# A change to a kernel

A Trainium2 kernel in raw Bass. Each change is traced through the code before it is run; then its result is given, and at the end why.

## The inputs

From the reference program:

~~~python
D_MODEL = 1024
BATCH = 1
SEQ = 2048
DEPTH = 1
DEC_BATCH = 8
DEC_SEQ = 8
PAST_LEN = 8192
PAGE_SIZE = 128
A_HEADS = 8
A_HEAD_DIM = 64
D_A = A_HEADS * A_HEAD_DIM
Q_BLOCK = 128
FORGET_BIAS = 3.0
B_HEADS = 4
B_KEY_DIM = 64
B_VAL_DIM = 128
D_BK = B_HEADS * B_KEY_DIM
D_B = B_HEADS * B_VAL_DIM
GLA_LOW_RANK = 16
GLA_TAU = 16.0
GLA_CHUNK = 64
D_C = D_MODEL // 2
CONV_W = 3
N_BRANCH = 3
EPS = 1e-6
SPLIT_SIZES = (D_A, D_A, D_A, A_HEADS, D_A,
               D_BK, D_BK, D_B, GLA_LOW_RANK, D_B,
               D_C, D_C, D_C, D_C,
               N_BRANCH * D_MODEL)
N_IN = sum(SPLIT_SIZES)
kernel_name = 'hybrid_fox_gla_shortconv_decode_step'
_drawn_inputs = setup_inputs
def setup_inputs(seed: int = 0) -> dict:
    key = jax.random.key(seed)
    ks = jax.random.split(key, 24)
    f32 = jnp.float32
    n_pages = PAST_LEN // PAGE_SIZE
    n_used = DEC_BATCH * n_pages
    n_pool = (n_used * 5) // 4
    def nrm(k, shape, s):
        return jax.random.normal(k, shape, f32) * s
    x_prompt = nrm(ks[0], (BATCH, SEQ, D_MODEL), 1.0)
    x_sample = nrm(ks[1], (DEC_BATCH, DEC_SEQ, D_MODEL), 1.0)
    cache_k = nrm(ks[2], (DEPTH, n_pool, PAGE_SIZE, A_HEADS, A_HEAD_DIM), 1.0)
    cache_v = nrm(ks[3], (DEPTH, n_pool, PAGE_SIZE, A_HEADS, A_HEAD_DIM), 1.0)
    cache_logf = jax.nn.log_sigmoid(FORGET_BIAS + nrm(ks[4], (DEPTH, n_pool, PAGE_SIZE, A_HEADS), 1.0))
    state_gla = nrm(ks[5], (DEPTH, DEC_BATCH, B_HEADS, B_KEY_DIM, B_VAL_DIM), 0.5)
    state_conv = nrm(ks[6], (DEPTH, DEC_BATCH, CONV_W - 1, D_C), 1.0)
    page_table = jax.random.permutation(ks[7], n_pool)[:n_used].reshape(DEC_BATCH, n_pages).astype(jnp.int32)
    g_norm = 1.0 + nrm(ks[8], (DEPTH, D_MODEL), 0.05)
    w_in = nrm(ks[9], (DEPTH, D_MODEL, N_IN), D_MODEL ** -0.5)
    b_forget = FORGET_BIAS + nrm(ks[10], (DEPTH, A_HEADS), 0.1)
    w_gla_up = nrm(ks[11], (DEPTH, GLA_LOW_RANK, D_BK), GLA_LOW_RANK ** -0.5)
    b_gla = nrm(ks[12], (DEPTH, D_BK), 0.01)
    g_gla = 1.0 + nrm(ks[13], (DEPTH, D_B), 0.05)
    conv_w = nrm(ks[14], (DEPTH, CONV_W, D_C), CONV_W ** -0.5)
    w_branch_a = nrm(ks[15], (DEPTH, D_A, D_MODEL), D_A ** -0.5)
    w_branch_b = nrm(ks[16], (DEPTH, D_B, D_MODEL), D_B ** -0.5)
    w_branch_c = nrm(ks[17], (DEPTH, D_C, D_MODEL), D_C ** -0.5)
    w_out = nrm(ks[18], (DEPTH, D_MODEL, D_MODEL), D_MODEL ** -0.5)
    g_final = 1.0 + nrm(ks[19], (D_MODEL,), 0.05)
    return {'x_prompt': x_prompt, 'x_sample': x_sample,
            'cache_k': cache_k, 'cache_v': cache_v, 'cache_logf': cache_logf,
            'state_gla': state_gla, 'state_conv': state_conv, 'page_table': page_table,
            'g_norm': g_norm, 'w_in': w_in, 'b_forget': b_forget, 'w_gla_up': w_gla_up,
            'b_gla': b_gla, 'g_gla': g_gla, 'conv_w': conv_w, 'w_branch_a': w_branch_a,
            'w_branch_b': w_branch_b, 'w_branch_c': w_branch_c, 'w_out': w_out, 'g_final': g_final}
def setup_inputs(seed=0):
    import zlib
    import numpy as np
    out = dict(_drawn_inputs(seed))
    spreads = {}
    factors = {'cache_logf': 5.088, 'b_gla': 8.0, 'g_gla': 3.897}
    for name, (base, spread) in spreads.items():
        noise = np.random.default_rng([zlib.crc32(name.encode()), seed]).standard_normal(out[name].shape)
        drawn = base * np.exp(spread * noise) if base else spread * noise
        out[name] = __import__('jax').numpy.asarray(drawn.astype(out[name].dtype))
    for name, factor in factors.items():
        out[name] = (out[name] * factor).astype(out[name].dtype)
    return out
~~~

## The kernel

This version passes the check below. Parts that the changes do not touch are left out, as marked.

~~~python
from contextlib import ExitStack
import concourse.bass as bass
from concourse import mybir
from concourse.alu_op_type import AluOpType as ALU
ACT = mybir.ActivationFunctionType
AX = mybir.AxisListType
F32 = mybir.dt.float32
F32R = mybir.dt.float32r
BF16 = mybir.dt.bfloat16
I32 = mybir.dt.int32
P = 128
D_MODEL = 1024
KC = D_MODEL // P
SEQ, DEC_BATCH, DEC_SEQ = 2048, 8, 8
PAST_LEN, PAGE = 8192, 128
# ... lines 16 to 18 left out
HEADS, HEAD_DIM = 8, 64
D_A = HEADS * HEAD_DIM
B_HEADS, B_KEY, B_VAL = 4, 64, 128
D_BK, D_B = B_HEADS * B_KEY, B_HEADS * B_VAL
# ... lines 23 to 27 left out
PROMPT_TILES = SEQ // P
TILES = PROMPT_TILES + 1
ROWS = TILES * P
BLK = 512
Z_QA, Z_KA, Z_VA, Z_GA, Z_QKB, Z_VB, Z_GB, Z_XC, Z_BC, Z_CC, Z_GC, Z_MG = range(12)
N_BLOCKS = Z_MG + 3 * D_MODEL // BLK
TABLES = "natural_log_exp_and_others"
TAIL = HEADS + LOW_RANK
# ... lines 36 to 47 left out
    def sem(self, name):
        self.used.append(self.nc.alloc_semaphore(f"{self.phase}_{name}"))
        return self.used[-1]
# ... lines 51 to 57 left out
        self.ident = m.sb("ident", [P, P])
# ... lines 59 to 63 left out
        self.decay = m.sb("decay", [P, 2, PROMPT_TILES, HEADS])
# ... lines 65 to 103 left out
def wait_from(eng, sem, count):
    if not isinstance(count, int) or count > 0:
        eng.wait_ge(sem, count)
def project(nc, arena, x_all, g_norm, w_main, w_tail, z, tail_t, kv_out, g_gla, conv_w, state_conv, ext_prompt, ext_sample,
            conv_prompt, conv_sample, y_c, w_up, b_gla, state_gla, o_gla, gla_prompt, gla_sample, b_forget, logf, logf_prompt,
            logf_sample):
    GROUPS = [range(0, 9), range(9, TILES)]
    TAIL_TILES = [[range(0, 3), range(3, 6), range(6, 9)], [range(9, 13), range(13, 17)]]
    ORDER = [Z_QKB, Z_VB, "tail", Z_XC, Z_CC, Z_BC, Z_GC, Z_GA, Z_GB, Z_QA, Z_KA, Z_VA] + list(range(Z_MG, N_BLOCKS))
    HT = len(GROUPS[0])
    W_RING, RAW, Z_RING, PS_RING = 9, arena.W_RAW, 4, 3
    HALO = CONV_W - 1
    LAST = TILES - 1
# ... lines 117 to 144 left out
    CONV_STEPS = 2 * CONV_W - 1
    PAIRS = B_HEADS // 2
# ... lines 147 to 152 left out
    for c, at in enumerate(BASE):
# ... lines 154 to 159 left out
    KW = B_KEY
    with ExitStack() as stack:
        m = Pool(nc, stack, "prj")
        ident, gain, taps, cu, x_in, w_raw = arena.ident, arena.gain, arena.taps, arena.cu, arena.x_in, arena.w_raw
# ... lines 164 to 199 left out
        o_sb = m.sb("o_sb", [P, D_B])
# ... lines 201 to 210 left out
        t_ps = m.ps("t_ps", [P, 2, BLK])
# ... lines 212 to 219 left out
        x_ready, turned = m.sem("x_ready"), m.sem("turned")
# ... lines 221 to 543 left out
            def split(s):
                act.wait_ge(w_loaded[s % RAW], 16 * (s // RAW + 1))
                if s >= W_RING:
                    wait_slice_free(act, *SLICES[s - W_RING])
                act.copy(w_hi[:, s % W_RING, 0:columns(s)], w_raw[:, s % RAW, 0:columns(s)]).then_inc(whi_ready, 1)
# ... lines 549 to 658 left out
        def _(dve):
# ... lines 660 to 668 left out
            def split(s):
                dve.wait_ge(whi_ready, s + 1)
                dve.tensor_tensor(w_lo[:, s % W_RING, 0:columns(s)], w_raw[:, s % RAW, 0:columns(s)],
                                  w_hi[:, s % W_RING, 0:columns(s)].bitcast(F32), ALU.subtract).then_inc(wlo_ready, 1)
# ... lines 673 to 711 left out
            def gla(c, step):
# ... lines 713 to 751 left out
                elif step == 9:
                    dve.wait_ge(expb_ready, c + 1)
                    wait_from(dve, o_done, c)
                    for hh in range(2):
                        last = dve.tensor_tensor(q_in[half(hh), :, hh, :], q_bd[half(hh), :, hh, :], exp_b[half(hh)], ALU.mult)
# ... lines 757 to 783 left out
            def forget(step):
# ... lines 785 to 791 left out
                elif step == 4:
                    lf, before = arena.fg_lf, arena.fg_before
                    dve.wait_ge(fg_step, 2)
                    dve.wait_ge(fg_exp, 3)
                    dve.tensor_tensor(lf[:].rearrange("p t h -> p (t h)"), arena.fg_low[:], arena.fg_soft[:], ALU.subtract).then_inc(fg_step, 1)
# ... lines 797 to 801 left out
                elif step == 6:
                    hi, lo = (arena.decay[:, n].rearrange("p t h -> p (t h)") for n in range(2))
                    dve.wait_ge(fg_summed, 1)
                    dve.tensor_scalar(arena.fg_neg[:], t_ps[:, 1, 0:FP], -1.0, None, ALU.mult).then_inc(fg_step, 1)
# ... lines 806 to 808 left out
                    dve.tensor_tensor(lo, arena.fg_neg[:], hi, ALU.subtract).then_inc(fg_step, 1)
# ... lines 810 to 822 left out
            for u in range(len(UNITS)):
                g, b, t = UNITS[u]
                first, last = (g == 0 and b == ORDER[0]), (g == 0 and b == ORDER[-1])
# ... lines 826 to 846 left out
        def _(pe):
            pe.wait_ge(ident_ready, 1)
            def turn(t):
                pe.wait_ge(x_ready, t + 1)
                if t >= 1:
                    pe.wait_ge(lo_ready, t)
                for k in range(KC):
                    mm = pe.transpose(t_ps[:, k // 4, (k % 4) * P:(k % 4 + 1) * P],
                                      x_in[:, t % 2, k * P:(k + 1) * P], ident[:])
                mm.then_inc(turned, 1)
# ... lines 857 to 871 left out
            def tail_unit(u):
                g, b, i = UNITS[u]
                s = SLICE_OF[g, b, 0]
                tiles = slice(slot_of(TAIL_TILES[g][i][0]), slot_of(TAIL_TILES[g][i][-1]) + 1)
# ... lines 876 to 878 left out
                for k in range(KC):
                    at = slice(k * TAIL, (k + 1) * TAIL)
# ... lines 881 to 948 left out
            def forget(step):
                if step == 2:
                    pe.wait_ge(fg_loaded, 48)
                    pe.wait_ge(lo_ready, TILES)
                    for t in range(TILES):
                        src = arena.fg_logits_t[:, t * P:(t + 1) * P] if t < PROMPT_TILES else arena.fg_logits_s[:]
# ... lines 955 to 965 left out
            for u in range(len(UNITS)):
                g, b, t = UNITS[u]
                first, last = (g == 0 and b == ORDER[0]), (g == 0 and b == ORDER[-1])
# ... lines 969 to 983 left out
def attend_prompt(nc, arena, z, y_a, cache_logf, cache_k, page_table, decay_past):
    T = PROMPT_TILES
    AUG = HEAD_DIM + 3
    QG = 4
    GROUPS = T // QG
    NEG = -1.0e30
    MAX_UNITS = [[(i, c) for i in range(QG * g, QG * (g + 1)) for c in range(g + 1)] for g in range(GROUPS)]
    MAX_OF = {u: n for n, u in enumerate(u for us in MAX_UNITS for u in us)}
    FIN = [(g, j) for g in range(GROUPS) for j in range(QG * (g + 1))]
# ... lines 993 to 1001 stand in the diff
        own_k, own_q = m.sb("k_aug", [P, 2, T, AUG]), m.sb("q_aug", [P, 2, T, AUG + 3])
        own_v = m.sb("v_raw", [P, 2, T, HEAD_DIM])
        v_hi = m.sb("v_hi", [P, 2, T, HEAD_DIM + 1], F32R)
        v_lo = m.sb("v_lo", [P, 2, T, HEAD_DIM], F32R)
        decay = arena.decay
        kA = m.sb("kA", [P, 2, SEQ], F32R)
        qA = m.sb("qA", [P, 2, SEQ], F32R)
        kB = m.sb("kB", [P, 2, SEQ], F32R)
        qB = m.sb("qB", [P, 2, SEQ], F32R)
# ... lines 1011 to 1013 left out
        o_sb = m.sb("o_sb", [P, 2, BLK])
# ... lines 1015 to 1017 left out
        ident = arena.ident
# ... lines 1019 to 1027 left out
        d_hi = m.sb("d_hi", [P, HEADS, PAGE], F32R)
        later = m.sb("later", [P, P])
        max_ps = m.ps("max_ps", [P, 2, BLK])
# ... lines 1031 to 1037 stand in the diff
        turned, max_turned = m.sem("turned"), m.sem("max_turned")
        k_high, q_high, max_set = m.sem("k_high"), m.sem("q_high"), m.sem("max_set")
        k_low, q_low = m.sem("k_low"), m.sem("q_low")
# ... lines 1041 to 1048 left out
        o_ready = m.sem("o_ready")
        stored = m.sem("stored")
        later_made, gathered, past_stored = m.sem("later_made"), m.sem("gathered"), m.sem("past_stored")
# ... lines 1052 to 1058 stand in the diff
        def k_of(h):
            return arena.k_first[:, h] if h < 2 else own_k[:, h % 2]
        def q_of(h):
            return arena.q_first[:, h] if h < 2 else own_q[:, h % 2]
        def v_of(h):
            return arena.v_first[:, h] if h < 2 else own_v[:, h % 2]
        def slot_of(h):
            return h if h < 2 else 2 + h % 2
        def loads_of(h):
# ... lines 1068 to 1087 stand in the diff
                        per = 3 if g == 0 else 2
                        units = MAX_UNITS[g + 1][per * j:per * (j + 1)]
                        for u in units:
                            do.maximum(h, u)
# ... lines 1092 to 1119 stand in the diff
                pages = slice(group * P, (group + 1) * P)
                sp.wait_ge(past_step, 3 * group + 3)
                sp.dma_start(decay_past[pages, 0:HEADS], d_hi[:].bitcast(F32)).then_inc(past_stored, 16)
                sp.dma_start(decay_past[pages, HEADS:2 * HEADS], cum[:]).then_inc(past_stored, 16)
            def load(h):
# ... lines 1125 to 1131 stand in the diff
            def store(pair, tiles, ready):
                sp.wait_ge(o_ready, pair * (2 * GROUPS) + ready)
                dst = y_a[0:SEQ, pair * P:(pair + 1) * P].rearrange("(t p) c -> p t c", p=P)
                sp.dma_start(dst[:, tiles], out[:, tiles]).then_inc(stored, 16)
            def begin_sample():
                flat = page_table.rearrange("n p -> (n p)")
# ... lines 1138 to 1144 stand in the diff
                    sp.dma_start(arena.pairs[:, :, part], src.unsqueeze(0)).then_inc(arena.table_loaded, 16)
                for i, b in enumerate((Z_QA, Z_KA, Z_VA)):
# ... lines 1147 to 1149 left out
                for g in range(ring):
                    pages = page_numbers(nc, arena.table[0:1, bass.ds(g * CHUNK_PAGES, CHUNK_PAGES)], k_view.shape[0])
                    for j in range(CHUNK_PAGES):
                        src = k_view[bass.ds(pages[j], 1)].rearrange("a k x -> (a k) x")
                        sp.dma_start(arena.k_raw[:, g, j], src).then_inc(arena.k_loaded[g], 16)
# ... lines 1155 to 1158 left out
            for pair in range(HEADS // 2):
# ... lines 1160 to 1164 left out
                if pair == HEADS // 2 - 1:
                    begin_sample()
                    for g in range(GROUPS):
                        store(pair, slice(QG * g, QG * (g + 1)), GROUPS + g + 1)
                else:
                    store(pair, slice(0, T), 2 * GROUPS)
            sp.wait_ge(stored, 16 * (HEADS // 2 - 1 + GROUPS))
# ... lines 1172 to 1183 stand in the diff
            pool.wait_ge(consts, FIRST_CONSTS + 3)
            pool.affine_select(out=ident_b[:], in_=ident_b[:], compare_op=ALU.not_equal, fill=1.0, base=0,
                               pattern=[[-1, P]], channel_multiplier=1).then_inc(consts, 1)
            pool.affine_select(out=after_b[:], in_=zero_b[:], compare_op=ALU.is_ge, fill=NEG, base=0,
                               pattern=[[-1, P]], channel_multiplier=1).then_inc(consts, 1)
            pool.affine_select(out=before_b[:], in_=zero_b[:], compare_op=ALU.is_ge, fill=NEG, base=0,
                               pattern=[[1, P]], channel_multiplier=-1).then_inc(consts, 1)
            pool.memset(later[:], 1.0).then_inc(consts, 1)
            pool.wait_ge(consts, CONSTS - 2)
            pool.affine_select(out=later[:], in_=later[:], compare_op=ALU.is_gt, fill=0.0, base=0,
                               pattern=[[-1, P]], channel_multiplier=1).then_inc(consts, 1)
            pool.wait_ge(consts, CONSTS - 1)
            by_seq = later[:].rearrange("p (s n) -> p s n", s=IN_GROUP)
            pool.affine_select(out=by_seq, in_=by_seq, compare_op=ALU.is_ge, fill=0.0, base=N_PAGES - 1,
                               pattern=[[N_PAGES, IN_GROUP], [0, N_PAGES]], channel_multiplier=-1).then_inc(consts, 1)
# ... lines 1199 to 1213 stand in the diff
                    if pair >= 1 and g == 0 and j == 0:
                        gather(pair)
                def weigh(self, s):
                    _, w = width(*FIN[s % N_FIN])
                    pool.wait_ge(phi_ready, s + 1)
                    wait_from(pool, pv_done, s + 1 - P_RING)
                    pool.tensor_tensor(p_lo[:, s % P_RING, 0:w], probs[:, s % P_RING, 0:w], p_hi[:, s % P_RING, 0:w].bitcast(F32),
                                       ALU.subtract).then_inc(plo_ready, 1)
            all_steps(GpSimdPart())
        @block.scalar
        def _(act):
            act.preload_act_table_set(TABLES)
            def high(s):
                _, w = width(*FIN[s % N_FIN])
                act.wait_ge(exp_done, s + 1)
# ... lines 1229 to 1245 stand in the diff
                    act.copy(qA[HEAD_DIM:AUG, h % 2, at], t_ps[HEAD_DIM:AUG, 1, :]).then_inc(max_set, 1)
                def score(self, s):
                    _, w = width(*FIN[s % N_FIN])
                    act.wait_ge(st_done, s + 1)
                    wait_from(act, plo_ready, s + 1 - P_RING)
                    act.activation(probs[:, s % P_RING, 0:w], st_ps[:, s % 2, 0:w], ACT.Exp).then_inc(exp_done, 1)
                    if s >= 1:
# ... lines 1253 to 1274 stand in the diff
                        dve.wait_ge(turned, (h - 1) * TURNS)
# ... lines 1276 to 1327 stand in the diff
                    i, c = u
                    n = MAX_OF[u]
                    dve.wait_ge(scored, h * N_MAX + (n + 1))
                    dve.tensor_reduce(part_max[:, i, c:c + 1], max_ps[:, n % 2, 0:min(BLK, (i + 1) * P - c * BLK)],
                                      AX.X, ALU.max).then_inc(reduced, 1)
                def negate(self, h, g):
                    tiles = slice(QG * g, QG * (g + 1))
                    dve.wait_ge(reduced, h * N_MAX + (MAX_OF[MAX_UNITS[g][-1]] + 1))
                    if h >= 2 and g == 0:
                        dve.wait_ge(q_loaded[slot_of(h)], loads_of(h))
                    dve.tensor_reduce(q_of(h)[:, tiles, AUG + 2], part_max[:, tiles, 0:g + 1], AX.X, ALU.max,
                                      negate=True).then_inc(max_ready, 1)
                def turn_back(self, h, g):
                    n = h * GROUPS + g
                    dve.wait_ge(o_back, n + 1)
                    o = o_ps[:, n % 2].rearrange("p (t c) -> p t c", t=QG)
                    dve.reciprocal(rden[:, n % 2], o[:, :, HEAD_DIM]).then_inc(norm, 1)
                    dve.wait_ge(norm, n + 1)
                    if g == 0 and h % 2 == 0:
                        wait_from(dve, stored, h // 2 * 16)
                    dst = out[:, QG * g:QG * (g + 1), h % 2 * HEAD_DIM:(h % 2 + 1) * HEAD_DIM]
                    dve.tensor_tensor(dst, o[:, :, 0:HEAD_DIM],
                                      rden[:, n % 2].unsqueeze(2).broadcast_to([P, QG, HEAD_DIM]), ALU.mult).then_inc(o_ready, 1)
            all_steps(VectorPart())
        @block.tensor
        def _(pe):
# ... lines 1354 to 1387 stand in the diff
                    for t in range(QG):
                        mm = pe.transpose(t_ps[0:AUG, 1, t * P:(t + 1) * P], src[:, QG * g + t, :], ident[:])
                    mm.then_inc(max_turned, 1)
                def maximum(self, h, u):
# ... lines 1392 to 1400 stand in the diff
                    diag = c * BLK + w == end
                    o = max_ps[:, n % 2, 0:w]
                    mm = pe.matmul(o, qA[:, h % 2, i * P:end], kA[:, h % 2, c * BLK:c * BLK + w], start=True, stop=not diag)
                    if diag:
                        mm = pe.matmul(o[:, w - P:w], ident_b[:], after_b[:], start=False, stop=True)
                    mm.then_inc(scored, 1)
                def score(self, s):
                    h, n = divmod(s, N_FIN)
                    hh = h % 2
                    g, j = FIN[n]
# ... lines 1411 to 1418 stand in the diff
                    pe.matmul(st_ps[:, s % 2, 0:w], kA[:, hh, j * P:(j + 1) * P], qA[:, hh, q0:q0 + w],
                              start=True, stop=False)
                    mm = pe.matmul(st_ps[:, s % 2, 0:w], kB[:, hh, j * P:(j + 1) * P], qB[:, hh, q0:q0 + w],
# ... lines 1422 to 1425 left out
                def weigh(self, s):
                    h, n = divmod(s, N_FIN)
                    hh = h % 2
                    g, j = FIN[n]
# ... lines 1430 to 1436 stand in the diff
                    hi, lo = p_hi[:, s % P_RING, 0:w], p_lo[:, s % P_RING, 0:w]
                    pe.matmul(o[0:HEAD_DIM + 1], v_hi[:, hh, j], hi, start=(j == 0), stop=False, skip_group_check=True)
                    pe.matmul(o[0:HEAD_DIM], v_lo[:, hh, j], hi, start=False, stop=False, skip_group_check=True)
                    pe.matmul(o[0:HEAD_DIM + 1], v_hi[:, hh, j], lo, start=False, stop=(n + 1 in FIN_END),
                              skip_group_check=True).then_inc(pv_done, 1)
                def turn_back(self, h, g):
                    n = h * GROUPS + g
                    pe.wait_ge(o_taken, n + 1)
                    for t in range(QG):
                        mm = pe.transpose(o_ps[:, n % 2, t * P:(t + 1) * P], o_sb[:, n % 2, t * P:(t + 1) * P], ident[:])
                    mm.then_inc(o_back, 1)
            all_steps(TensorPart())
def attend_sample(nc, arena, z, cache_k, cache_v, logf, decay_past, y_a, o_gla, branch_a):
    CP = CHUNK_PAGES
    CK = CP * PAGE
    PAIRS = HEADS // 2
    R = HEADS * DEC_SEQ
# ... lines 1454 to 1460 left out
    with ExitStack() as stack:
        m = Pool(nc, stack, "sa")
        table, pairs, k_raw, tok, ident = arena.table, arena.pairs, arena.k_raw, arena.tok, arena.ident
# ... lines 1464 to 1466 left out
        v_hi = m.sb("v_hi", [P, 2, CP, D_A], F32R)
        v_lo = m.sb("v_lo", [P, 2, CP, D_A], F32R)
# ... lines 1469 to 1497 left out
        o_sb = m.sb("o_sb", [R, D_A])
# ... lines 1499 to 1507 left out
        t_ps = m.ps("t_ps", [P, 2, BLK])
# ... lines 1509 to 1521 left out
        turned, khi_ready, klo_ready = m.sem("turned"), m.sem("khi_ready"), m.sem("klo_ready")
# ... lines 1523 to 1529 left out
        vhi_ready, vlo_ready, weighed, kept = m.sem("vhi_ready"), m.sem("vlo_ready"), m.sem("weighed"), m.sem("kept")
# ... lines 1531 to 1544 left out
        def q_of(n):
            return q_both[:, n % 2]
        @block.sync
        def _(sp):
# ... lines 1549 to 1558 left out
            def page(at, j, dst, view, sem):
                sp.dma_start(dst[:, j], view[bass.ds(at, 1)].rearrange("a k x -> (a k) x")).then_inc(sem, 16)
            def load_k(g, slot, pages):
                for j in range(CP):
                    sp.wait_ge(turned, (g - RING) * CP + (j + 1))
                    page(pages[j], j, k_raw[:, slot], k_view, k_loaded[slot])
            def load_v(w, slot, pages, first=False):
                for j in range(CP):
                    if not first and j % (CP // 2) == 0:
                        sp.wait_ge(vlo_ready, (w - RING) * 2 + (1 if j == 0 else 2))
# ... lines 1569 to 1584 left out
            sp.wait_ge(turned, G * CP)
# ... lines 1586 to 1592 left out
        def _(pool):
# ... lines 1594 to 1618 left out
            def place(n):
# ... lines 1620 to 1622 left out
                if n >= 2:
                    pool.wait_ge(scored, (n - 1) * CHUNKS)
                    pool.wait_ge(new_scored, n - 1)
                    pool.wait_ge(vlo_ready, 2 * ((n - 1) * CHUNKS + 2))
                toks = slice(n * DEC_SEQ, (n + 1) * DEC_SEQ)
                for hh in range(2):
                    part = slice(hh * HEAD_DIM, (hh + 1) * HEAD_DIM)
                    for c0, src in ((0, qT_hi), (R, qT_lo)):
                        at = c0 + hh * DEC_SEQ
# ... lines 1632 to 1634 left out
            def low_values(w):
                pool.wait_ge(vhi_ready, w + 1)
                for half in range(2):
                    at = slice(half * (CP // 2), (half + 1) * (CP // 2))
# ... lines 1639 to 1648 left out
        def _(act):
            act.preload_act_table_set(TABLES)
            def load_d(g):
                if is_chunk(g):
                    src = decay_past[g * CP:(g + 1) * CP].rearrange("j h k -> h j k")
# ... lines 1654 to 1667 left out
            def take(g):
                act.wait_ge(added, g + 1)
                wait_from(act, exp_done, g // 2 - 1)
                act.copy(scores[rows(g % 2), g // 2 % 2, 0:CK], s_ps[0:R, g % 2]).then_inc(taken, 1)
# ... lines 1672 to 1892 left out
            def turn(g, j):
                if j == 0:
                    pe.wait_ge(k_loaded[g % RING], 16 * CP * (g // RING + 1))
                wait_from(pe, klo_ready, g * CP + (j - 1))
                for pair in range(PAIRS):
                    mm = pe.transpose(t_ps[:, j % 2, pair * PAGE:(pair + 1) * PAGE], k_raw[:, g % RING, j, pair * P:(pair + 1) * P], ident[:])
                mm.then_inc(turned, 1)
# ... lines 1900 to 1994 left out
def merge_and_project(nc, arena, z, y_a, o_gla, y_c, x_all, branches, w_out, g_final, y_prompt, y_sample):
    CH = D_A // P
    NB = 3
    NH = D_MODEL // BLK
    UNITS = [(t, i) for t in range(TILES) for i in range(NB)]
    LAST = TILES - 1
# ... lines 2001 to 2004 left out
    with ExitStack() as stack:
        m = Pool(nc, stack, "mo")
        ident, in_a, in_b, mg, raw, mt0 = arena.ident, arena.in_a, arena.in_b, arena.mg, arena.raw, arena.mt0
# ... lines 2008 to 2013 left out
        with ExitStack() as first:
            w = first.enter_context(nc.sbuf_tensor("mo_w", [P, NB, CH, 2, D_MODEL], F32R))
            in_c = first.enter_context(nc.sbuf_tensor("mo_in_c", [P, BLK], F32))
# ... lines 2017 to 2023 left out
        t_ps = m.ps("t_ps", [P, 2, CH, P])
# ... lines 2025 to 2036 left out
        y_ready, turned = m.sem("y_ready"), m.sem("turned")
# ... lines 2038 to 2145 left out
            def split(s):
                act.wait_ge(w_loaded[s], 16)
                act.copy(w[:, s // CH, s % CH, 0], stage_of(s)).then_inc(whi_ready, 1)
# ... lines 2149 to 2213 left out
            def split(s):
                dve.wait_ge(whi_ready, s + 1)
                dve.tensor_tensor(w[:, s // CH, s % CH, 1], stage_of(s), w[:, s // CH, s % CH, 0].bitcast(F32),
                                  ALU.subtract).then_inc(wlo_ready, 1)
# ... lines 2218 to 2287 left out
            def turn(u):
                t, i = UNITS[u]
                if i < 2:
                    pe.wait_ge(y_ready, 2 * t + i + 1)
                else:
                    pe.wait_ge(c_loaded, 16 * (t + 1))
                wait_from(pe, lo_ready, u - 1)
                src = in_a[:, t % 2, 0] if i == 0 else in_b[:, t % 2, 0] if i == 1 else in_c[:]
                for k in range(CH):
                    mm = pe.transpose(t_ps[:, u % 2, k], src[:, k * P:(k + 1) * P], ident[:])
                mm.then_inc(turned, 1)
# ... lines 2299 to 2383 left out
    out.update(x_all=x_all, w_main=main, w_tail=w_tail)
# ... lines 2385 to 2409 left out
~~~

## The check

Each version is built for the chip and then run in the instruction-level simulator with its race detector on. The run must end, and the outputs must be finite and agree with the reference within bounds. A version can fail by a data race, a semaphore race, a deadlock, NaN or inf, wrong values, a read of memory that it has not written, or a refusal by the build. The simulator fills memory that was never written with NaN and refuses most reads of bytes that still belong to an earlier tile.

## Change 1, to the kernel above

~~~diff
--- before.py
+++ after.py
@@ -993,9 +993,12 @@
     N_MAX, N_FIN = len(MAX_OF), len(FIN)
     STEPS = HEADS * N_FIN
     FIN_END = [sum(QG * (x + 1) for x in range(g + 1)) for g in range(GROUPS)]
-    LAG, BACK = 4, 2
+    LAG, TAKE, BACK = 4, 1, 2
+    TURN_ORDER = [x for c in range(GROUPS) for x in ((0, c), (1, c))]
+    TURN_AT = {(2, 4): 0, (2, 6): 1, (2, 8): 2, (2, 10): 3, (3, 0): 4, (3, 2): 5, (3, 4): 6, (3, 6): 7}
+    MAX_TURN_AT = {(0, 3): 1, (1, 7): 2, (2, 10): 3, (3, 14): 0}
     P_RING = 6
-    TURNS = 2 * GROUPS
+    TURNS = len(TURN_ORDER)
     IN_GROUP = P // N_PAGES
     with ExitStack() as stack:
         m = Pool(nc, stack, "pa")
@@ -1031,7 +1034,8 @@
         st_ps = m.ps("st_ps", [P, 2, BLK])
         o_ps = m.ps("o_ps", [P, 2, BLK])
         t_ps = m.ps("t_ps", [P, 2, BLK])
-        consts, padded, filled = m.sem("consts"), m.sem("padded"), m.sem("filled")
+        consts, k_padded, q_padded, filled = m.sem("consts"), m.sem("k_padded"), m.sem("q_padded"), m.sem("filled")
+        o_padded, first_b = m.sem("o_padded"), m.sem("first_b")
         k_loaded, q_loaded, v_loaded = (arena.kqv_loaded[n] + m.sems(x, 2) for n, x in enumerate(("k_loaded", "q_loaded", "v_loaded")))
         vhi_ready, vlo_ready = m.sem("vhi_ready"), m.sem("vlo_ready")
         decay_set = m.sem("decay_set")
@@ -1052,7 +1056,8 @@
         scanned, whole_ready, later_summed = m.sem("scanned"), m.sem("whole_ready"), m.sem("later_summed")
         rest_ready, past_step = m.sem("rest_ready"), m.sem("past_step")
         block = stack.enter_context(nc.Block())
-        FIRST_CONSTS, CONSTS = 4, 13
+        FIRST_CONSTS, MASKS, CONSTS = 4, 10, 13
+        B_LOW, B_HIGH = (slice(0, HEAD_DIM), slice(HEAD_DIM, P)), (slice(HEAD_DIM, P), slice(0, HEAD_DIM))
         def width(g, j):
             first = max(0, j - QG * g)
             return first, (QG - first) * P
@@ -1068,20 +1073,23 @@
             return 16 if h < 2 else 16 * (h // 2)
         def all_steps(do):
             do.split(0)
+            do.split_low(0, 0)
+            do.split_low(0, 1)
             do.decay(0)
-            for c in range(TURNS):
-                do.turn(0, c)
+            for n in range(4):
+                do.turn(0, n)
             for u in MAX_UNITS[0]:
                 do.maximum(0, u)
             do.negate(0, 0)
             do.turn_max(0, 0)
-            ends = {}
             for s in range(STEPS + LAG + BACK):
                 h, n = divmod(s, N_FIN)
                 if s < STEPS:
                     g, j = FIN[n]
                     last = h == HEADS - 1
                     do.score(s)
+                    if h == 0 and g == 0:
+                        do.turn(0, 4 + j)
                     if h % 2 == 0:
                         do.past(h // 2, g, j)
                     if g < GROUPS - 1:
@@ -1092,28 +1100,28 @@
                         if units and units[-1] == MAX_UNITS[g + 1][-1]:
                             do.negate(h, g + 1)
                     if not last:
-                        if g == 1 and j == 4:
+                        if (g, j) == (1, 4):
                             do.split(h + 1)
-                        if g == 2 and j == 7:
+                        if g == 2 and j in (0, 2):
+                            do.split_low(h + 1, j // 2)
+                        if (g, j) == (2, 3):
                             do.decay(h + 1)
-                        if g == 2 and j >= 8:
-                            do.turn(h + 1, j - 8)
-                        if g == 3 and j < 8 and j % 2 == 1:
-                            do.turn(h + 1, GROUPS + j // 2)
-                        if g == 3 and 9 <= j < 9 + QG:
-                            do.maximum(h + 1, MAX_UNITS[0][j - 9])
-                            if j == 8 + QG:
+                        if (g, j) in TURN_AT:
+                            do.turn(h + 1, TURN_AT[g, j])
+                        if g == 3 and 8 <= j < 8 + QG:
+                            do.maximum(h + 1, MAX_UNITS[0][j - 8])
+                            if j == 7 + QG:
                                 do.negate(h + 1, 0)
+                    if (g, j) in MAX_TURN_AT and (g < GROUPS - 1 or not last):
+                        do.turn_max(h if g < GROUPS - 1 else h + 1, MAX_TURN_AT[g, j])
                 if LAG <= s < STEPS + LAG:
                     do.weigh(s - LAG)
-                if s < STEPS:
-                    if j == QG * (g + 1) - 1 and (g < GROUPS - 1 or not last):
-                        do.turn_max(*((h, g + 1) if g < GROUPS - 1 else (h + 1, 0)))
-                done = s - LAG - BACK
-                if done >= 0 and done % N_FIN + 1 in FIN_END:
-                    do.turn_back(done // N_FIN, FIN_END.index(done % N_FIN + 1))
+                for do_it, done in ((do.take, s - LAG - TAKE), (do.turn_back, s - LAG - BACK)):
+                    if 0 <= done < STEPS and done % N_FIN + 1 in FIN_END:
+                        do_it(done // N_FIN, FIN_END.index(done % N_FIN + 1))
         class Part:
-            past = decay = turn = turn_max = maximum = negate = score = weigh = turn_back = split = lambda self, *where: None
+            past = decay = turn = turn_max = maximum = negate = lambda self, *where: None
+            score = weigh = take = turn_back = split = split_low = past
         @block.sync
         def _(sp):
             def store_past(group):
@@ -1125,7 +1133,7 @@
                 if h >= 4:
                     sp.wait_ge(turned, (h - 1) * TURNS)
                     sp.wait_ge(max_turned, (h - 1) * GROUPS)
-                    sp.wait_ge(vlo_ready, h - 1)
+                    sp.wait_ge(vlo_ready, 2 * (h - 1))
                 for b, dst, done in ((Z_KA, k_of(h), k_loaded), (Z_QA, q_of(h), q_loaded), (Z_VA, v_of(h), v_loaded)):
                     src = z[b, 0:SEQ, h * HEAD_DIM:(h + 1) * HEAD_DIM].rearrange("(t p) c -> p t c", p=P)
                     sp.dma_start(dst[:, :, 0:HEAD_DIM], src).then_inc(done[slot_of(h)], 16)
@@ -1138,7 +1146,7 @@
                 ring, chunks = arena.RING, DEC_BATCH * CHUNKS
                 sp.wait_ge(turned, 2 * TURNS)
                 sp.wait_ge(max_turned, 2 * GROUPS)
-                sp.wait_ge(vlo_ready, 2)
+                sp.wait_ge(vlo_ready, 4)
                 sp.dma_start(arena.table[:], flat.unsqueeze(0)).then_inc(arena.table_loaded, 16)
                 for part, first in enumerate((ring, ring - 2)):
                     src = flat[first * CHUNK_PAGES:(first + chunks - ring) * CHUNK_PAGES].rearrange("(c j) -> c j", j=CHUNK_PAGES)
@@ -1172,12 +1180,17 @@
             sp.wait_ge(past_stored, 16 + 32 * (HEADS // 2))
         @block.gpsimd
         def _(pool):
+            def pad(x, hh):
+                pool.memset(x[HEAD_DIM:P, hh].bitcast(F32), 0.0).then_inc(q_padded, 1)
             def ones_of(k, q, done):
                 pool.memset(k[:, :, :, HEAD_DIM + 2:HEAD_DIM + 3], 1.0).then_inc(done, 1)
                 pool.memset(q[:, :, :, HEAD_DIM:HEAD_DIM + 2], float(HEAD_DIM) ** 0.5).then_inc(done, 1)
                 pool.memset(q[:, :, :, HEAD_DIM + 2:HEAD_DIM + 3], 0.0).then_inc(done, 1)
                 pool.memset(q[:, :, :, AUG:AUG + 2], 1.0).then_inc(done, 1)
             ones_of(arena.k_first, arena.q_first, consts)
+            pool.wait_ge(consts, FIRST_CONSTS)
+            pad(qA, 0)
+            pool.wait_ge(q_padded, 1)
             pool.memset(v_hi[:, :, :, HEAD_DIM:HEAD_DIM + 1].bitcast(F32), 1.0).then_inc(consts, 1)
             pool.memset(zero_b[:], 0.0).then_inc(consts, 1)
             pool.memset(ident_b[:], 0.0).then_inc(consts, 1)
@@ -1199,15 +1212,17 @@
             def gather(group):
                 pool.wait_ge(past_stored, 16)
                 wait_from(pool, past_step, 3 * group)
+                wait_from(pool, gathered, 16 * group)
                 pool.indirect_dma_start(lf[:], None, cache_logf.rearrange("l n k h -> (l n) (k h)"),
                                         bass.IndirectOffsetOnAxis(ap=page_of[:, group:group + 1], axis=0)).then_inc(gathered, 16)
-                pool.wait_ge(gathered, 16 * (group + 1))
             class GpSimdPart(Part):
-                def split(self, h):
-                    pool.wait_ge(vhi_ready, h + 1)
-                    pool.tensor_tensor(v_lo[:, h % 2], v_of(h), v_hi[:, h % 2, :, 0:HEAD_DIM].bitcast(F32),
+                def split_low(self, h, half):
+                    tiles = slice(half * T // 2, (half + 1) * T // 2)
+                    if half == 0:
+                        pool.wait_ge(vhi_ready, h + 1)
+                    pool.tensor_tensor(v_lo[:, h % 2, tiles], v_of(h)[:, tiles], v_hi[:, h % 2, tiles, 0:HEAD_DIM].bitcast(F32),
                                        ALU.subtract).then_inc(vlo_ready, 1)
-                    if h == 0:
+                    if h == 0 and half == 1:
                         gather(0)
                         ones_of(own_k, own_q, filled)
                 def past(self, pair, g, j):
@@ -1229,17 +1244,22 @@
                 wait_from(act, pv_done, s + 1 - P_RING)
                 act.copy(p_hi[:, s % P_RING, 0:w], probs[:, s % P_RING, 0:w]).then_inc(phi_ready, 1)
             class ScalarPart(Part):
-                def turn(self, h, c):
-                    hh, at = h % 2, slice((c % GROUPS) * BLK, (c % GROUPS + 1) * BLK)
-                    bank = c % 2 if h == 0 else 0
-                    if c == 0:
-                        act.wait_ge(padded, 2 * min(h + 1, 2))
+                def turn(self, h, n):
+                    is_q, c = TURN_ORDER[n]
+                    hh, at = h % 2, slice(c * BLK, (c + 1) * BLK)
+                    bank = n % 2 if h == 0 else 0
+                    if n == 0:
                         wait_from(act, st_done, (h - 1) * N_FIN)
-                    act.wait_ge(turned, h * TURNS + (c + 1))
-                    if c < GROUPS:
+                    act.wait_ge(turned, h * TURNS + (n + 1))
+                    if not is_q:
+                        act.wait_ge(k_padded, min(h + 1, 2))
                         act.copy(kA[0:AUG, hh, at], t_ps[0:AUG, bank, :]).then_inc(k_high, 1)
                     else:
+                        act.wait_ge(q_padded, min(h + 1, 2))
                         act.mul(qA[0:AUG, hh, at], t_ps[0:AUG, bank, :], HEAD_DIM ** -0.5).then_inc(q_high, 1)
+                    if h == 0:
+                        act.mul((kB, qB)[is_q][B_HIGH[is_q], hh, at], t_ps[0:HEAD_DIM, bank, :],
+                                (1.0, HEAD_DIM ** -0.5)[is_q]).then_inc(first_b, 1)
                 def turn_max(self, h, g):
                     at = slice(g * BLK, (g + 1) * BLK)
                     act.wait_ge(max_turned, h * GROUPS + (g + 1))
@@ -1253,22 +1273,22 @@
                         high(s - 1)
                     if s == STEPS - 1:
                         high(s)
-                def turn_back(self, h, g):
+                def take(self, h, g):
                     n = h * GROUPS + g
                     act.wait_ge(pv_done, h * N_FIN + FIN_END[g])
-                    act.wait_ge(padded, 5)
+                    act.wait_ge(o_padded, 1)
                     wait_from(act, o_back, n - 1)
                     act.copy(o_sb[0:HEAD_DIM + 1, n % 2], o_ps[0:HEAD_DIM + 1, n % 2]).then_inc(o_taken, 1)
             all_steps(ScalarPart())
         @block.vector
         def _(dve):
-            def pad(x, hh):
-                dve.memset(x[HEAD_DIM:P, hh].bitcast(F32), 0.0).then_inc(padded, 1)
+            def pad(x, hh, done):
+                dve.memset(x[HEAD_DIM:P, hh].bitcast(F32), 0.0).then_inc(done, 1)
             class VectorPart(Part):
                 def split(self, h):
                     dve.wait_ge(v_loaded[slot_of(h)], loads_of(h))
                     wait_from(dve, pv_done, (h - 1) * N_FIN)
-                    wait_from(dve, vlo_ready, h - 1)
+                    wait_from(dve, vlo_ready, 2 * (h - 1))
                     dve.tensor_copy(v_hi[:, h % 2, :, 0:HEAD_DIM], v_of(h)).then_inc(vhi_ready, 1)
                 def decay(self, h):
                     if h >= 2:
@@ -1276,52 +1296,56 @@
                     dve.tensor_copy(k_of(h)[:, :, HEAD_DIM:HEAD_DIM + 2],
                                     decay[:, :, :, h:h + 1].rearrange("p a t h -> p t (a h)")).then_inc(decay_set, 1)
                     if h == 0:
-                        pad(kA, 0)
-                        pad(qA, 0)
-                def turn(self, h, c):
-                    hh, at = h % 2, slice((c % GROUPS) * BLK, (c % GROUPS + 1) * BLK)
-                    bank = c % 2 if h == 0 else 0
-                    if c == 0:
+                        pad(kA, 0, k_padded)
+                def turn(self, h, n):
+                    is_q, c = TURN_ORDER[n]
+                    hh, at = h % 2, slice(c * BLK, (c + 1) * BLK)
+                    bank = n % 2 if h == 0 else 0
+                    if n == 0:
                         wait_from(dve, st_done, (h - 1) * N_FIN)
-                    dve.wait_ge(turned, h * TURNS + (c + 1))
+                    dve.wait_ge(turned, h * TURNS + (n + 1))
                     src = t_ps[0:HEAD_DIM, bank, :]
-                    if c < GROUPS:
+                    if not is_q:
                         dve.wait_ge(k_high, h * GROUPS + (c + 1))
-                        dve.tensor_copy(kB[HEAD_DIM:P, hh, at], src)
-                        dve.tensor_tensor(kB[0:HEAD_DIM, hh, at], src, kA[0:HEAD_DIM, hh, at].bitcast(F32), ALU.subtract).then_inc(k_low, 1)
+                        if h > 0:
+                            dve.tensor_copy(kB[B_HIGH[0], hh, at], src)
+                        dve.tensor_tensor(kB[B_LOW[0], hh, at], src, kA[0:HEAD_DIM, hh, at].bitcast(F32), ALU.subtract).then_inc(k_low, 1)
                     else:
-                        dve.wait_ge(q_high, h * GROUPS + (c - GROUPS + 1))
-                        dve.tensor_scalar(qB[0:HEAD_DIM, hh, at], src, HEAD_DIM ** -0.5, None, ALU.mult)
-                        dve.scalar_tensor_tensor(out=qB[HEAD_DIM:P, hh, at], in0=src, scalar=HEAD_DIM ** -0.5,
+                        dve.wait_ge(q_high, h * GROUPS + (c + 1))
+                        if h > 0:
+                            dve.tensor_scalar(qB[B_HIGH[1], hh, at], src, HEAD_DIM ** -0.5, None, ALU.mult)
+                        dve.scalar_tensor_tensor(out=qB[B_LOW[1], hh, at], in0=src, scalar=HEAD_DIM ** -0.5,
                                                  in1=qA[0:HEAD_DIM, hh, at].bitcast(F32), op0=ALU.mult, op1=ALU.subtract).then_inc(q_low, 1)
                 def past(self, pair, g, j):
-                    if pair == 0 and g == 0 and j < 3:
-                        if j < 2:
-                            pad((kA, qA)[j], 1)
+                    if pair == 0 and (g, j) == (0, 3):
+                        dve.memset(o_sb[HEAD_DIM:P], 0.0).then_inc(o_padded, 1)
+                    if pair == 0 and (g, j) in ((2, 0), (2, 2)):
+                        if j == 0:
+                            pad(kA, 1, k_padded)
                         else:
-                            dve.memset(o_sb[HEAD_DIM:P], 0.0).then_inc(padded, 1)
+                            pad(qA, 1, q_padded)
                     if g == 1:
                         if j == 0:
                             dve.wait_ge(gathered, pair * 16 + 16)
                             dve.wait_ge(past_stored, pair * 32 + 16)
                         by_head = lf[:].rearrange("p (k h) -> p h k", h=HEADS)[:, j]
                         dve.tensor_tensor_scan(cum[:, j], by_head, by_head, 0.0, ALU.add, ALU.bypass).then_inc(scanned, 1)
-                    if g != 2:
+                    if g < 2:
                         return
                     log_rest = lf[:].rearrange("p (h k) -> p h k", h=HEADS)
                     wide = rest[:].unsqueeze(2).broadcast_to([P, HEADS, PAGE])
-                    if j == 0:
+                    if (g, j) == (2, 0):
                         dve.wait_ge(scanned, pair * HEADS + HEADS)
                         dve.tensor_copy(whole[:], cum[:, :, PAGE - 1]).then_inc(whole_ready, 1)
-                    if j == 4:
+                    if (g, j) == (2, 4):
                         dve.wait_ge(later_summed, pair + 1)
                         dve.tensor_tensor(rest[:], t_ps[:, 1, 0:HEADS], whole[:], ALU.add).then_inc(rest_ready, 1)
-                    if j == 5:
+                    if (g, j) == (3, 9):
                         dve.wait_ge(rest_ready, pair + 1)
                         dve.tensor_tensor(log_rest, wide, cum[:], ALU.subtract).then_inc(past_step, 1)
-                    if j == 6:
+                    if (g, j) == (3, 11):
                         dve.tensor_tensor(d_hi[:], wide, cum[:], ALU.subtract).then_inc(past_step, 1)
-                    if j == 7:
+                    if (g, j) == (3, 13):
                         dve.wait_ge(past_step, pair * 3 + 2)
                         dve.tensor_tensor(cum[:], log_rest, d_hi[:].bitcast(F32), ALU.subtract).then_inc(past_step, 1)
                 def maximum(self, h, u):
@@ -1354,34 +1378,42 @@
             class TensorPart(Part):
                 def past(self, pair, g, j):
                     if g == 2 and j == 2:
+                        pe.wait_ge(consts, CONSTS)
                         pe.wait_ge(whole_ready, pair + 1)
                         pe.wait_ge(max_set, 2 * pair * GROUPS + 3)
                         pe.matmul(t_ps[:, 1, 0:HEADS], later[:], whole[:], start=True, stop=True).then_inc(later_summed, 1)
-                def turn(self, h, c):
-                    bank = c % 2 if h == 0 else 0
-                    if c == 0:
-                        pe.wait_ge(consts, FIRST_CONSTS)
-                        if h >= 2:
-                            pe.wait_ge(filled, 4)
+                def turn(self, h, n):
+                    is_q, c = TURN_ORDER[n]
+                    bank = n % 2 if h == 0 else 0
+                    if h >= 2 and n == 0:
+                        pe.wait_ge(filled, 4)
+                    if n == 0:
+                        pe.wait_ge(consts, 1)
                         pe.wait_ge(k_loaded[slot_of(h)], loads_of(h))
                         pe.wait_ge(decay_set, h + 1)
                         wait_from(pe, q_low, h * GROUPS)
-                    if c == GROUPS:
+                    if n == 1:
+                        pe.wait_ge(consts, FIRST_CONSTS)
                         pe.wait_ge(q_loaded[slot_of(h)], loads_of(h))
-                    before = c - 2 if h == 0 else c - 1
-                    if 0 <= before < GROUPS:
-                        pe.wait_ge(k_low, h * GROUPS + (before + 1))
-                    elif before >= GROUPS:
-                        pe.wait_ge(q_low, h * GROUPS + (before - GROUPS + 1))
-                    src = k_of(h) if c < GROUPS else q_of(h)[:, :, 0:AUG]
+                    before = n - 2 if h == 0 else n - 1
+                    if before >= 0:
+                        was_q, at = TURN_ORDER[before]
+                        pe.wait_ge((k_low, q_low)[was_q], h * GROUPS + (at + 1))
+                        if h == 0:
+                            pe.wait_ge(first_b, before + 1)
+                    src = q_of(h)[:, :, 0:AUG] if is_q else k_of(h)
                     for t in range(QG):
-                        mm = pe.transpose(t_ps[0:AUG, bank, t * P:(t + 1) * P], src[:, QG * (c % GROUPS) + t, :], ident[:])
+                        mm = pe.transpose(t_ps[0:AUG, bank, t * P:(t + 1) * P], src[:, QG * c + t, :], ident[:])
                     mm.then_inc(turned, 1)
                 def turn_max(self, h, g):
                     if g == 3 and h % 2 == 0:
                         pe.wait_ge(rest_ready, h // 2 + 1)
                     if h == 0 and g == 0:
+                        pe.wait_ge(q_low, 2)
+                        pe.wait_ge(first_b, 4)
+                    if h == 0 and g == 1:
                         pe.wait_ge(q_low, GROUPS)
+                        pe.wait_ge(first_b, TURNS)
                     wait_from(pe, max_set, h * GROUPS + g)
                     pe.wait_ge(max_ready, h * GROUPS + (g + 1))
                     src = q_of(h)[:, :, 3:AUG + 3]
@@ -1392,9 +1424,9 @@
                     i, c = u
                     n = MAX_OF[u]
                     if n == 0:
-                        pe.wait_ge(consts, CONSTS)
-                        pe.wait_ge(k_high, (h + 1) * GROUPS)
-                        pe.wait_ge(q_high, (h + 1) * GROUPS)
+                        pe.wait_ge(consts, MASKS)
+                    pe.wait_ge(k_high, h * GROUPS + (c + 1))
+                    pe.wait_ge(q_high, h * GROUPS + (i // QG + 1))
                     wait_from(pe, reduced, h * N_MAX + n - 1)
                     end = (i + 1) * P
                     w = min(BLK, end - c * BLK)
@@ -1411,8 +1443,11 @@
                     first, w = width(g, j)
                     if j == 0:
                         pe.wait_ge(max_set, h * GROUPS + (g + 1))
-                        pe.wait_ge(k_low, (h + 1) * GROUPS)
-                        pe.wait_ge(q_low, (h + 1) * GROUPS)
+                        pe.wait_ge(q_low, h * GROUPS + (g + 1))
+                        if h == 0:
+                            pe.wait_ge(first_b, 2 * (g + 1))
+                    if j % QG == 0:
+                        pe.wait_ge(k_low, h * GROUPS + (j // QG + 1))
                     wait_from(pe, exp_done, s - 1)
                     diag = j >= QG * g
                     q0 = (QG * g + first) * P
@@ -1430,7 +1465,7 @@
                     first, w = width(g, j)
                     pe.wait_ge(plo_ready, s + 1)
                     if n == 0:
-                        pe.wait_ge(vlo_ready, h + 1)
+                        pe.wait_ge(vlo_ready, 2 * (h + 1))
                     if j == 0:
                         wait_from(pe, o_ready, h * GROUPS + g - 1)
                     o = o_ps[:, (h * GROUPS + g) % 2, first * P:BLK]
~~~

### Trace

1. Hunks in the diff's order.
 - Constants: `TAKE`, `TURN_ORDER` (k0,q0,k1,q1,...), `TURN_AT`, `MAX_TURN_AT`; `TURNS` = 8 as before.
 - Semaphores: `padded` becomes `k_padded`, `q_padded`, `o_padded`; `first_b` is new. `MASKS` = 10; `B_LOW`/`B_HIGH` name partition halves.
 - `all_steps`: `split_low` in halves, 4 early turns, turns 4..7 during head 0 group 0, moved decay/turn/maximum/turn_max, `take` split from `turn_back`.
 - SP: `vlo_ready` counts doubled.
 - Pool: `pad(qA, 0)`, halved `v_lo`, and the `gathered` wait moved before the DMA.
 - ACT: new turn order, an extra write of `kB`/`qB` for h == 0, and `take`.
 - DVE: pads moved, B_HIGH writes only for h > 0, `past` spread to (3,9), (3,11), (3,13).
 - PE: narrower waits on `consts`, `k_high`, `q_high`, `k_low`, `q_low`, and new ones on `first_b`.

2. `consts` counts. `ones_of` gives 1..4, the `v_hi` ones 5, `zero_b` 6, `ident_b` 7, three selects 8..10, `later` 11..13. All increments come from Pool. PE turn n=0 waits 1, which is the k memset of column 66. Turn n=1 waits 4, covering the q columns. `maximum` waits 10, which covers `ident_b`, `after_b`, `before_b` and the `v_hi` ones used by `weigh`. PE reads `later` only in `past` at (2,2), behind `pe.wait_ge(consts, CONSTS)`. Closed.

3. Pads. Can `q_padded` >= 1 be met by the wrong engine? Pool gives the first increment and DVE the second at head 0 (2,2). DVE gets there only after its q turns waited on `q_high`, which ACT increments after `q_padded` >= 1, so the increments are ordered. `kA[.,1]` is padded at (2,0), and turn(1,0) at (2,4) waits `k_padded` 2. `qA[.,1]` is padded at (2,2), and turn(1,1) at (2,6) waits `q_padded` 2. `o_sb` is set at (0,3); `take` waits `o_padded` 1.

4. t_ps banks, head 0. Turns 0..3 use banks 0,1,0,1. Turn 2 waits `k_low` 1 and `first_b` 1; turn 3 waits `q_low` 1 and `first_b` 2. `turn_max(0,0)` writes bank 1 after `q_low` 2 and `first_b` 4. Could turn 5 overwrite bank 1 before ACT has read the maxima? PE `score(0)` waits `max_set` 1 before turns 4 and 5, which closes it. Turn 7 waits `q_low` 3 and `first_b` 6. `turn_max(0,1)` at (0,3) follows turn 7 on PE and waits `q_low` 4 and `first_b` 8.

5. t_ps, later heads. Turns use bank 0. Turn 0 waits `q_low` h*4; turn n waits on turn n-1's low. The `past` matmul in bank 1 at (2,2) waits `max_set` 8*pair+3, which is `turn_max` g=2 issued at (1,7). DVE reads it at (2,4), and `turn_max` g=3 at (2,10) waits `rest_ready`. Closed.

6. The new B_HIGH write. For k, ACT writes `kB[64:128]` while DVE writes `kB[0:64]`; for q the halves are swapped. These are the old destinations, and they are disjoint. Input partitions 0..63 and output 64..127 are equal in count. `score` at j=0 in head 0 waits `first_b` 2*(g+1), and group g reads k chunks 0..g and q chunk g, which are all among turns 0..2g+1. Every byte is ordered.
 Is there a bank conflict? ACT increments `k_high` on the first read of `t_ps`, then reads the same bank for `first_b`; DVE waits only `k_high` and reads that bank too. These two reads can overlap. The Trainium skill's PSUM page says reads by two engines on one bank and quadrant also collide on the chip. No printed wait separates them. Both are reads of data already complete, so no bytes change under either. Whether this check counts read with read is not stated by the task, so it stays the open risk.

7. Maxima. MAX_UNITS[1] has 8 units, taken 3,3,2 at j=0..2; negate comes at j=2 and the turn at (0,3). MAX_UNITS[2] has 12, done at (1,5), turn at (1,7). MAX_UNITS[3] has 16, done at (2,7), turn at (2,10). Next head: units at (3,8)..(3,11), negate at 11, turn at 14. Each precedes the `score` that waits `max_set`. At s=0, `maximum(0, (4,0))` waits `q_high` 2, given by turn 3. At (1,0), units with i=8 need `q_high` 3, from turn 5 at s=1. Unit (i,c) waits `k_high` c+1, and c ≤ i//4.

8. kA/qA reuse. turn(h+1,0) on ACT and DVE waits `st_done` h*40, so heads up to h-1 have been scored. `score` waits `q_low` h*4+g+1, and `k_low` h*4+j//4+1 at j%4==0. ACT's overwrite of `qA` rows 64..66 waits `max_turned`, which PE increments after the maximum matmuls of that group.

9. v. `split_low` halves are tiles 0..7 and 8..15. The second follows `vhi_ready` in Pool's order. Counts: `weigh` waits 2*(h+1), DVE `split` waits 2*(h-1), `load(h)` waits 2*(h-1), the low parts of head h-2 and earlier; `begin_sample` waits 4. Each matches its need.

10. take and turn_back. Group 0 ends at step 3: PE `weigh(3)` at s=7, ACT `take` at s=8, PE and DVE `turn_back` at s=9. `take` waits `pv_done` 4, already issued on PE. The last, done=319, takes at s=324 and turns at 325, and the range ends at 326. ACT `high(s-1)` waits `pv_done` s-6, also earlier. No cycle. The `o_ps` reuse: head 1 group 1 starts `weigh` at s=48 and needs head 0 group 3, turned back at s=45.

11. Past. Scans run at group 1 and `whole` at (2,0) after `scanned`. `lf` is overwritten at (3,9) after `rest_ready`, `d_hi` at (3,11), and `cum` at (3,13) after `past_step` 3*pair+2. `gather(pair)` waits `past_step` 3*pair and `gathered` 16*pair; the reader waits `gathered` 16*pair+16. The removed wait guarded only Pool's own order. The SP loop placing `store_past` is left out; the stores are first required at the next pair's (1,0), eleven steps after (3,13)'s head has moved on.
 Correction: (3,13) is n=37 and the next pair's (1,0) is n=4, one head later, so the distance is 47 steps. That leaves more room.

12. Weighing. Data orders, counts and deadlock paths close. The riskiest new access is ACT's second `t_ps` read beside DVE's. Its bytes are closed by `pe.wait_ge(first_b, before + 1)` and `first_b` in `score`, but its bank sharing is not closed by any wait. If the detector treats read with read as a bank conflict, it fails there first, at head 0's first turn. Otherwise nothing printed breaks. The forecast is a pass, with that conflict as the main doubt.

Verdict before the run: it passes the check (chance of passing: 64 in 100).

### Result

The version failed with a data race.

~~~text
PsumBankConflict: PSUM bank conflict (core 0): DVE READ(pa_t_ps) and the earlier Activation READ(pa_t_ps) both use PSUM bank 6, partitions 0-31, and nothing orders them: the earlier instruction is Activation instruction #1349 and engine DVE is only synchronized with Activation instructions through #1348.
Prior Instruction I-19113 : ACT Activation out=[dt.float32r@pa_kB_set+262144:[[4096, 64], [1, 512]]] in=[dt.float32@pa_t_ps_set:[[1024, 64], [1, 512]], 0, 1, 0] func=ActivationFunctionType.Identity  update:S[pa_first_b]++1
Current Instruction I-21422 : DVE TensorTensor wait:S[pa_k_high]>=1 out=[dt.float32r@pa_kB_set:[[4096, 64], [1, 512]]] in=[dt.float32@pa_t_ps_set:[[1024, 64], [1, 512]], dt.float32@pa_kA_set:[[4096, 64], [1, 512]]] op=AluOpType.subtract  update:S[pa_k_low]++1
~~~

## Trying a fix

Step 6 found this fault. Activation #1349 is the `first_b` read of `pa_t_ps`; DVE's subtract waits only `pa_k_high` >= 1, which reaches #1348. Both use bank 6. The q turns repeat it through `q_high`, so every head 0 turn on DVE needs `first_b` n + 1.

~~~diff
--- before.py
+++ after.py
@@ -1305,4 +1305,6 @@
                         wait_from(dve, st_done, (h - 1) * N_FIN)
                     dve.wait_ge(turned, h * TURNS + (n + 1))
+                    if h == 0:
+                        dve.wait_ge(first_b, n + 1)
                     src = t_ps[0:HEAD_DIM, bank, :]
                     if not is_q:
~~~

ACT increments `first_b` once per head 0 turn, 1 to 8, after both of its reads, so DVE's read of either bank now follows them. Inside its turn ACT waits only on `turned` and the pads before it increments `first_b`, and its earlier work needs nothing from DVE's same turn or later, so no cycle forms. Later heads have one ACT read, already ordered by `k_high` or `q_high`. The remaining risk is a second fault in the moved past work, whose `store_past` placement is left out. Chance of passing: 86 in 100.

The patched version passed the check.

The run confirms that `dve.wait_ge(first_b, n + 1)` in head 0 removes the reported conflict and that no second fault shows in this check; the patched version was not run on a chip. It cures the fault. It gives up only the overlap of DVE's head 0 reads with ACT's second read, which was the fault itself; ACT's extra writes and the new turn order stay. The one wait serves both the k and the q turns.

## Why change 1 failed

The deciding rule comes from the Trainium skill's PSUM page: accesses by two engines to one bank and quadrant must be ordered, reads against reads included. Before the change ACT read the bank once per turn, so `k_high` or `q_high` ordered that read before DVE's. On a chip the overlap can raise `PSUM_COLLISION` (status 1004) and give colliding readers wrong data; the message itself shows only missing order.

The trace in hindsight. Step 6 found the exact pair: "These two reads can overlap" and "No printed wait separates them". It then discounted it with "Both are reads of data already complete, so no bytes change under either", and step 12 forecast a pass with the conflict as its main doubt. The PSUM page that step 6 cited counts reads against reads as a collision and says that colliding readers mostly get wrong data. That fact and the missing wait decided the case before the run.

Step 12 rightly took `pe.wait_ge(first_b, before + 1)` to close the bytes only: that wait holds back PE, not DVE. The patched version gives DVE its own wait on `first_b`.

Step 11's correction places the next pair "one head later". `past` runs only at even heads, so the next pair begins two heads later; the 47 steps already count that, and nothing in the case turned on it.

To carry over. When a change adds a second read of a PSUM bank on an engine after the instruction that signals another engine, check that the other engine's own access to the same bank and quadrant is ordered against this later read too: two reads of one bank and quadrant by different engines conflict when nothing orders them, even when no byte changes.
